# A change to a kernel

A Trainium2 kernel in raw Bass. Each change is traced through the code before it is run; then its result is given, and at the end why.

## The inputs

From the reference program:

~~~python
D_MODEL = 1024
BATCH = 1
SEQ = 256
DEPTH = 2
HEAD_DIM = 64
N_HEADS_TOTAL = D_MODEL // HEAD_DIM
N_HEADS_A = N_HEADS_TOTAL // 4
N_HEADS_B = N_HEADS_TOTAL // 4
N_HEADS_C = N_HEADS_TOTAL // 2
N_KV_C = N_HEADS_C // 4
N_IDX_HEADS = 4
IDX_DIM = HEAD_DIM
TOPK_MAX = 256
WINDOW = 128
BLOCK = 128
ROPE_THETA = 10000.0
NORM_EPS = 1e-6
MIX_WIDTH = N_HEADS_TOTAL * HEAD_DIM
D_FF = -(-8 * D_MODEL // (3 * 256)) * 256
_COLS = (N_HEADS_A * HEAD_DIM, HEAD_DIM, HEAD_DIM,
         N_IDX_HEADS * IDX_DIM, IDX_DIM, N_IDX_HEADS,
         N_HEADS_B * HEAD_DIM, N_HEADS_B * HEAD_DIM, N_HEADS_B * HEAD_DIM,
         N_HEADS_C * HEAD_DIM, N_KV_C * HEAD_DIM, N_KV_C * HEAD_DIM)
IN_COLS = sum(_COLS)
CTX_LEN = 256
GRID_W = 64
EPS = 1e-6
A_HEADS = 4
A_QK = 128
A_V = 256
A_WIDTH = A_HEADS * A_V
A_CHUNK = 64
F_BIAS_LO = 3.0
F_BIAS_HI = 6.0
B_HEADS = 8
B_QK = 64
B_V = 128
B_WIDTH = B_HEADS * B_V
B_QBLOCK = 128
ROPE_AXIS_DIM = B_QK // 2
C_GROUPS = 4
N_BRANCH = 3
def setup_inputs(seed=0):
    out = dict(first_inputs(seed))
    for name, value in second_inputs(seed + 1).items():
        if name != "x":
            out[name + "_2"] = value
    return out
def setup_inputs(seed=0):
    import zlib
    import numpy as np
    out = dict(_drawn_inputs(seed))
    spreads = {}
    factors = {'ln1': 3.11,
     'ln2': 6.24,
     'qn_a': 8.0,
     'kn_a': 8.0,
     'qn_c': 8.0,
     'kn_c': 8.0,
     'sinks': 8.0,
     'g_out': 5.735,
     'norm_w_2': 8.0,
     'b_ada_2': 3.649,
     'a_norm_w_2': 8.0,
     'q_norm_w_2': 8.0,
     'k_norm_w_2': 8.0,
     'lambda_q1_2': 8.0,
     'lambda_k1_2': 8.0,
     'lambda_q2_2': 6.339,
     'lambda_k2_2': 8.0,
     'subln_w_2': 8.0}
    for name, (base, spread) in spreads.items():
        noise = np.random.default_rng([zlib.crc32(name.encode()), seed]).standard_normal(out[name].shape)
        drawn = base * np.exp(spread * noise) if base else spread * noise
        out[name] = jnp.asarray(drawn.astype(out[name].dtype))
    for name, factor in factors.items():
        out[name] = (out[name] * factor).astype(out[name].dtype)
    return out
~~~

## The kernel

This version passes the check below. Parts that the changes do not touch are left out, as marked.

~~~python
import numpy as np
import concourse.bass as bass
from concourse import mybir
from contextlib import ExitStack
P = 128
T = 256
D = 1024
KC = D // P
DEPTH = 2
D_FF = 2816
FC = D_FF // P
BEGUN = 1
# ... lines 13 to 20 left out
SECOND = [("ag", 2), ("aqk", 8), ("av", 8), ("az", 8), ("ao", 8), ("amerge", 16),
# ... lines 22 to 120 left out
def build(nc, stream, mods, consts, consts2, par1, par2, lam, ccols, xT, ctxT, outT):
# ... lines 122 to 134 left out
    WH = sb("WH", [P, 4, KC, P], f32r)
    WL = sb("WL", [P, 4, KC, P], f32r)
# ... lines 137 to 154 left out
    OC = P1[:, :, :].rearrange("p a b -> p (a b)")[:, 0:16 * KC].rearrange("p (i a b) -> p i a b", i=4, a=KC)
# ... lines 156 to 237 left out
    PS = ctx.enter_context(nc.psum_tensor("PS", [P, 8, 512], f32))
# ... lines 239 to 242 left out
    lo_done = [sem("lo_done_dve"), sem("lo_done_pool")]
    unit_done = sem("unit_done")
    bank_read = [sem(f"bank_read{i}") for i in range(4)]
# ... lines 246 to 270 left out
    gprep, gdve, gexp, gturn, uc_done = (sem(n) for n in ("gprep", "gdve", "gexp", "gturn", "uc_done"))
    st_done, nm_full, nms = (sem(n) for n in ("st_done", "nm_full", "nms"))
    qk_hi, v_hi, cm_hi, cm_done = (sem(n) for n in ("qk_hi", "v_hi", "cm_hi", "cm_done"))
# ... lines 274 to 295 left out
    def earlier(u):
        layer = (FIRST_UNITS - DOWN_UNITS + KC) // 4
        done = min(u // FIRST_UNITS, DEPTH)
        return done * layer + (u - done * FIRST_UNITS) // 4
    def evicted(eng, u):
        eng.wait_ge(bank_read[u % 4], earlier(u) + 1)
# ... lines 302 to 362 left out
        parts, last = unit_cuts(l), 8 * per_head(l) - 1
# ... lines 364 to 379 left out
        return {x: n for n, x in enumerate((c, a) for c in range(4) for y, z in cover(d, c, l) for a in range(y, z))}
    def score_at(c, a, l):
        if l:
            return c * 2 * P + (a - 2) * P
        return c * 4 * P + a * P if c < 2 else (c + 2) * 2 * P + (a - 2) * P
    def score_runs(d, l):
        runs = []
        for (c, a), n in cells(d, l).items():
            at = score_at(c, a, l)
            if runs and runs[-1][1] + runs[-1][2] * P == at:
                runs[-1][2] += 1
            else:
                runs.append([n, at, 1])
        return runs
    FLAT = PS[:, :, :].rearrange("p b n -> p (b n)")
    def second_pe(pe, feature_unit, token_pair, units_begun):
        def layer(l):
            st, t0 = stages(l), l * T
            idx = 4 + l
            moving, all_moving, ymoving = H2[:, :, :, t0:], H2, Y2[:, :, :, t0:]
            n = 2 * T - t0
            if l == 0:
                pe.wait_ge(ctx_added, 1)
            pe.wait_ge(sq_added, idx)
            pe.matmul(PS[:, 6, :], ones, SQ2[:, 0, :], start=True, stop=False)
            pe.wait_ge(sq_done, idx * KC + KC)
            pe.matmul(PS[:, 6, :] if l else PS[:, 6, T:2 * T], ones, SQ2[:, KC - 1, :] if l else SQ2[:, KC - 1, T:2 * T],
                      start=False, stop=True).then_inc(sum_done, 1)
            def filler():
                for half in range(2):
                    pe.wait_ge(lo_done[half], st["ag"] + 2)
                pe.matmul(PS[:, (st["ag"] + 1) % 4, 0:P], ident, ident, start=True, stop=True).then_inc(unit_done, 1)
            b = st["aqk"]
            units_begun([(st["ag"], all_moving, 2 * T), (b, moving, n), (b + 1, all_moving, 2 * T)], idx, filler)
            def qk(i, j):
                if j % 2:
                    feature_unit(b, i, j, all_moving, 2 * T)
                else:
                    feature_unit(b, i, j, moving, n)
            for j in range(2, 8):
                qk(0, j)
            token_pair(st["av"], 0, 0, H2, 0, 4)
            pe.wait_ge(gdve, l + 1)
            pe.wait_ge(gexp, l + 1)
            for at, rows in ((0, GI), (32, TG)):
                for d in range(2):
                    for c in range(4):
                        to = at + (4 * d + c) * 4
                        last = pe.transpose(PS[:, 7, to:to + 4], rows[0:4, d, c * P:(c + 1) * P], ident[0:4, 0:4])
            last.then_inc(gturn, 1)
            for j in (2, 4, 6):
# ... lines 431 to 438 stand in the diff
                pe.matmul(PS[:, 6, t0:], PICK[0:64, e // 2:e // 2 + 1].broadcast_to([64, P]), CMX[0:64, e % 2, t0:],
                          start=True, stop=True).then_inc(nm_full, 1)
            def head_scores(h):
                if h:
                    pe.wait_ge(weighted, 8 * l + 2 * h)
                for c in range(4):
                    a = max(2 * l, 2 * (c // 2))
                    at = score_at(c, a, l)
                    out, keys = FLAT[:, at:at + (4 - a) * P], slice(c * P, (c + 1) * P)
                    pe.matmul(out, QKH[:, 2 * h + 1, keys], QKH[:, 2 * h, a * P:], start=True, stop=False)
                    pe.matmul(out, QKH[:, 2 * h + 1, keys], QKL[:, 2 * h, a * P:], start=False, stop=False)
                    last = pe.matmul(out, QKL[:, 2 * h + 1, keys], QKH[:, 2 * h, a * P:], start=False, stop=True)
                last.then_inc(st_done, 1)
            def numerator(e, first):
                h, d = e // 2, e % 2
                at, past = cells(d, l), pairs_past(e, first, l)
                pe.wait_ge(elo, 8 * l + e + 1)
                if pair_bank(e, first, l) == 0:
                    pe.wait_ge(weighted, 8 * l + 8)
                elif past:
                    pe.wait_ge(post_done, past)
                for a in range(first, first + 2):
                    bank = pair_bank(e, first, l) + a - first
                    from_ = [c for c in range(4) if (c, a) in at]
                    for i, c in enumerate(from_):
                        begin, end = i == 0, i == len(from_) - 1
                        high, low = EBH[:, d, at[c, a], :], EBL[:, d, at[c, a], :]
                        pe.matmul(PS[:, bank, 0:T + 2], high, VH[:, c, h, :], start=begin, stop=False)
                        pe.matmul(PS[:, bank, 0:T], high, VL[:, c, h, :], start=False, stop=False)
                        last = pe.matmul(PS[:, bank, 0:T + 2], low, VH[:, c, h, :], start=False, stop=end)
                last.then_inc(num_done, 1)
            def gate_unit(x):
                u = st["az"] + x
                if x >= 2:
                    pe.wait_ge(bank_read[(u - 2) % 4], earlier(u - 2) + 1)
# ... lines 474 to 483 stand in the diff
                    head_scores(e // 2 + 1)
                if e < 7:
                    gate_unit(2 * e + 1)
                if e + 2 < 8:
                    spread(e + 2)
                if l == 0:
                    numerator(e, 2)
            gate_unit(14)
            gate_unit(15)
            pe.wait_ge(post_done, pairs_past(8, 2 * l, l))
            feature_unit(st["amerge"], 0, 0, moving, n)
            for h in range(4):
                pe.wait_ge(heads_normed, 4 * l + h + 1)
                for v in range(2):
                    k = 2 * h + v
                    if k >= 4:
                        pe.wait_ge(gated, 24 * l + k - 3 + BEGUN)
                    for a in range(2 * l, 4):
                        last = pe.transpose(PS[:, turn_banks[k % 4], a * P:(a + 1) * P], HT[:, h, a, v * P:(v + 1) * P], ident)
                    last.then_inc(heads_turned, 1)
            for u in range(st["amerge"] - 4, st["amerge"]):
                pe.wait_ge(bank_read[u % 4], earlier(u) + 1)
            def merge(b, branch, count=16):
                def pair(i, j):
                    if j % 2:
                        feature_unit(b, i, j, ymoving, n, (y_done, (3 * l + branch) * KC))
                    else:
                        feature_unit(b, i, j, moving, n)
                looped(pe, b, count, 4, pair)
            b = st["amerge"]
            for j in range(1, 4):
                if j % 2:
                    feature_unit(b, 0, j, ymoving, n, (y_done, 3 * l * KC))
                else:
                    feature_unit(b, 0, j, moving, n)
            merge(b + 4, 0, 12)
            def query_sums(x):
                evicted(pe, st["bq"] + x)
                for q in range(2 * l, 4):
                    at = 16 * q + 2 * x
                    last = pe.matmul(PS[:, 5, at:at + 2], SQB[:, x % 2, q * P:(q + 1) * P], heads[:, 0::64],
                                     start=True, stop=True)
                last.then_inc(pms, 1)
            def key_sums(x):
                evicted(pe, st["bk"] + x)
                if x == 1:
                    pe.wait_ge(q2_read, l + 1)
                if x >= 2:
                    pe.wait_ge(prs, 8 * l + x - 1)
                pe.matmul(PS[:, 4 + x % 2, :], heads, SQB[:, x % 2, :], start=True, stop=True).then_inc(pms, 1)
            def rotate(x):
# ... lines 535 to 543 left out
            for x in range(8):
                feature_unit(st["bq"], 0, x, moving, n)
# ... lines 546 to 594 left out
            def piece(x, begin, end):
                u = st["bz"] + x
                if begin == 0:
                    for half in range(2):
                        pe.wait_ge(lo_done[half], u + 1)
# ... lines 600 to 602 left out
                for k in range(begin, end):
                    pe.matmul(out, WH[:, u % 4, k, :], moving[:, 0, k, :], start=(k == 0), stop=False)
                    pe.matmul(out, WH[:, u % 4, k, :], moving[:, 1, k, :], start=False, stop=False)
                    last = pe.matmul(out, WL[:, u % 4, k, :], moving[:, 0, k, :], start=False, stop=(k == KC - 1))
                if end == KC:
                    last.then_inc(unit_done, 1)
# ... lines 609 to 619 left out
            for j in range(4):
                pe.wait_ge(bank_read[(st["bz"] + j) % 4], earlier(st["bz"] + j))
# ... lines 622 to 625 left out
            for f in range(len(steps)):
# ... lines 627 to 631 left out
                for x, part in pieces(f, l):
                    piece(x, *unit_cuts(l)[part])
# ... lines 634 to 640 left out
            for j in range(4):
                pe.wait_ge(bank_read[(st["bmerge"] + j) % 4], earlier(st["bmerge"] + j))
# ... lines 643 to 664 left out
            looped(pe, st["cz"], 8, 4, lambda i, j: feature_unit(st["cz"], i, j, moving, n))
            merge(st["cmerge"], 2)
            looped(pe, st["out"], 8, 4, lambda i, j: feature_unit(st["out"], i, j, moving, n, (a_done, l * KC)))
# ... lines 668 to 693 left out
    def second_act(act, done, next_high, high_half, exponentials, sigmoids, gate_functions, inverse_root, chain, root, squared):
        def layer(l):
# ... lines 696 to 707 left out
            def copied(b, dst, lo, scale=1.0):
                def body(i, j):
# ... lines 710 to 713 left out
                    next_high(b, i, j)
                return body
            def values(b):
                def body(j):
                    done(b, 0, j)
                    bank, row = (b + j) % 4, j % 2 * 2
                    act.activation(V2[:, row:row + 2, (j // 2 * 2) * P:(j // 2 * 2 + 2) * P],
                                   PS[:, bank, :].rearrange("p (b c) -> p b c", b=2),
                                   ACT.Copy).then_inc(bank_read[bank], 1)
                    next_high(b, 0, j)
                return body
            def halves(b):
                def body(j):
                    done(b, 0, j)
                    bank = (b + j) % 4
                    if l == 0:
                        act.activation(FOLD[:, j % 4, :], PS[:, bank, T:2 * T], ACT.Copy).then_inc(f_copied, 1)
                    elif j % 2:
                        act.activation(FOLD[:, j % 4, :], PS[:, bank, 0:T], ACT.Copy).then_inc(bank_read[bank], 1)
                    next_high(b, 0, j)
                return body
            u = st["ag"]
            done(u, 0, 0)
            act.activation(GT, PS[:, u % 4, :], ACT.Identity,
                           bias=P2[:, l, PAR2["bif"]:PAR2["bif"] + 1]).then_inc(bank_read[u % 4], 1)
            next_high(u, 0, 0)
            next_high(u, 0, 1)
            act.wait_ge(bank_read[u % 4], earlier(u) + 1)
            for d in range(2):
                ins = act.activation(GI[0:4, d, :], GT[64 * d:64 * d + 4, :], ACT.Copy)
                if d:
                    ins.then_inc(bank_read[(u + 1) % 4], 1)
                chain(act.activation(GF[0:4, d, :], GT[64 * d + 32:64 * d + 36, :], ACT.Copy))
            chain.wait()
            chain(act.activation(CF[0:4, :, :], GF[0:4, :, :], ACT.Abs))
            chain.wait()
            chain(act.activation(CF[0:4, :, :], CF[0:4, :, :], ACT.Exp, scale=-1.0))
            chain.wait()
            act.activation(CF[0:4, :, :], CF[0:4, :, :], ACT.Ln, bias=EPSC[0:4, 1:2]).then_inc(gprep, 1)
            b = st["aqk"]
            for x in range(8):
                done(b, 0, x)
                lo, scale = (0, float(P) ** -0.5) if x % 2 else (t0, 1.0)
                act.activation(QKH[:, x, lo:], PS[:, (b + x) % 4, 0:2 * T - lo], ACT.Copy,
                               scale=scale).then_inc(qk_hi, 1)
                next_high(b, 0, x)
                if x == 7:
                    act.wait_ge(gdve, l + 1)
                    act.activation(CMX[0:4, :, :], CM[0:4, :, :], ACT.Copy).then_inc(cm_hi, 1)
                    act.activation(TG[0:4, :, :], TG[0:4, :, :], ACT.Exp, scale=-1.0).then_inc(gexp, 1)
            b = st["av"]
            for x in range(8):
                done(b, 0, x)
# ... lines 767 to 775 stand in the diff
                    act.wait_ge(nmd, 8 * l + e - 1)
                    act.wait_ge(decayed, 8 * l + e - 1)
                act.activation(NMS[:, e % 2, t0:], PS[:, 6, t0:], ACT.Copy).then_inc(nms, 1)
            def decays(e):
                d, h = e % 2, e // 2
                at = cells(d, l)
                act.wait_ge(nmd, 8 * l + e + 1)
                act.wait_ge(nms, 8 * l + e + 1)
                if e >= 2:
                    act.wait_ge(num_done, pairs_past(e - 1, 2 * l, l))
                for c in range(4):
                    bias = UC[:, 4 * d + c, h:h + 1]
                    if c >= 2 * l:
                        last = act.activation(EBF[:, d, at[c, c], :], NMD[:, d, c * P:(c + 1) * P], ACT.Exp, bias=bias)
                    for y, z in beyond(d, c, l):
                        last = act.activation(EBF[:, d, at[c, y]:at[c, y] + z - y, :].rearrange("p a b -> p (a b)"),
                                              NMS[:, d, y * P:z * P], ACT.Exp, bias=bias)
                last.then_inc(decayed, 1)
            def high(e):
                d, cut = e % 2, slice(0, len(cells(e % 2, l)))
                act.wait_ge(weighted, 8 * l + e + 1)
                act.activation(EBH[:, d, cut, :], EBF[:, d, cut, :], ACT.Copy).then_inc(ehi, 1)
            def gate_unit(x):
                b, k = st["az"], x % 8
                bank = 7 if x % 2 else 3
                done(b, 0, x)
                if x < 8:
                    act.activation(G[:, k, t0:], PS[:, bank, 0:n], ACT.Tanh, scale=0.5).then_inc(sig_done, 1)
                else:
                    act.activation(PS[:, bank, 0:n], PS[:, bank, 0:n], ACT.Tanh, scale=0.5).then_inc(o_sig, 1)
                next_high(b, 0, x)
            def squares(h):
                act.wait_ge(post_done, pairs_past(2 * h + 2, 2 * l, l))
                if h:
                    act.wait_ge(heads_sq, 4 * l + h)
                for a in range(2 * l, 4):
                    ins = act.activation(WASTE[:, a, :], HT[:, h, a, :], ACT.Square, accum_out=MSQ[:, h, a:a + 1])
# ... lines 813 to 818 stand in the diff
                gate_unit(2 * e)
                decays(e + 1)
                high(e + 1)
                gate_unit(2 * e + 1)
                if e + 2 < 8:
                    spread_copy(e + 2)
                if e % 2 == 0 and e:
                    squares(e // 2 - 1)
            squares(3)
            exponentials()
            act.wait_ge(heads_sq, 4 * (l + 1))
            inverse_root(RSQ[:, :, 2 * l:], VSQ[:, :, 2 * l:], MSQ[:, :, 2 * l:], 1.0 / 256, None, heads_rs)
            gate_functions()
            gate_unit(14)
            gate_unit(15)
            sigmoids()
            for k in range(KC):
                act.wait_ge(gated, 24 * l + k + 1 + BEGUN)
                act.activation(Y2[:, 0, k, t0:], G[:, k, t0:], ACT.Copy).then_inc(yhi, 1)
            def z_gate(name, branch):
                b = st[name]
                def body(i, j):
                    done(b, i, j)
                    bank = (b + j) % 4
                    y = 4 * i + ((3 * l + branch) * KC + j)
                    act.activation(SG[:, j % 2, t0:], PS[:, bank, 0:n], ACT.Sigmoid).then_inc(sig_done, 1)
                    next_high(b, i, j)
                    act.wait_ge(gated, y + 1 + BEGUN)
                    act.activation(Y2[:, 0, bass.ds(4 * i + j, 1), t0:], YB[:, bass.ds(4 * i + j, 1), t0:],
                                   ACT.Copy).then_inc(yhi, 1)
                looped(act, b, 8, 4, body)
            def merge(name, branch, last=None):
                b = st[name]
                def body(i, j):
                    bank = (b + j) % 4
                    if j % 2 == 0:
                        done(b, i, j)
                        act.wait_ge(bank_read[(b + j - 1) % 4], i + (earlier(b + j - 1) + 1))
                        act.activation(SG[:, j // 2, t0:], PS[:, bank, 0:n], ACT.Sigmoid).then_inc(bank_read[bank], 1)
                    next_high(b, i, j)
                if last is None:
                    looped(act, b, 16, 4, body)
                    return
                looped(act, b, 12, 4, body)
                for j in range(3):
                    body(3, j)
                for k in range(KC - 1):
                    last(k)
                body(3, 3)
                last(KC - 1)
            merge("amerge", 0)
            exponentials()
            def projected(b, x, dst, lo, gain, place):
# ... lines 872 to 877 left out
                next_high(b, 0, x)
# ... lines 879 to 894 left out
            for j in range(4):
                act.wait_ge(bank_read[(st["bv"] + j) % 4], earlier(st["bv"] + j))
# ... lines 897 to 900 left out
            gate_functions()
# ... lines 902 to 926 left out
            for x in ended(-1, l):
                z_unit(x)
                next_high(st["bz"], 0, x)
# ... lines 930 to 982 left out
            if l == DEPTH - 1:
                for i in range(2):
                    for j in range(4):
                        next_high(st["out"], i, j)
            else:
                for k in range(KC):
                    if k < KC - 1:
                        next_high(st["out"], 0, k)
                    evicted(act, st["out"] + k)
                    squared(XX[:, k, :], SQ2[:, k, :])
                next_high(st["out"], 0, KC - 1)
        for l in range(DEPTH):
            layer(l)
    def second_dve(dve, done, next_low, refine, chain, refined, squares_added):
        def layer(l):
# ... lines 998 to 1014 left out
            for k in range(KC):
                low(k)
            next_low(st["ag"], 0, 0)
            next_low(st["ag"], 0, 1)
            chain(dve.memset(TG[0:4, :, :], 0.0))
            chain(dve.tensor_scalar(CMX[0:64, :, :], NX2[0:64, 0:2, :], 0.0, None, ALU.mult))
            chain(dve.tensor_copy(VH[:, :, :, T:T + 2], ones[:, 0:32].rearrange("p (b h c) -> p b h c", b=4, h=4)))
            chain(dve.tensor_tensor(PICK, ident[:, 0:4], ident[:, 32:36], ALU.add))
            def scan_forward(dst, src, other, op):
                chain.wait()
                chain(dve.tensor_tensor_scan(dst[0:4, 0, :], src[0:4, 0, :], other(slice(0, 2 * T), 0), 0.0, op, op))
            def scan_back(dst, src, other, op):
                chain(dve.tensor_tensor_scan(dst[0:4, 1, 0:T][:, ::-1], src[0:4, 1, 0:T][:, ::-1],
                                             other(slice(0, T), 1)[:, ::-1], 0.0, op, op))
                chain.wait()
                chain(dve.tensor_tensor_scan(dst[0:4, 1, T:][:, ::-1], src[0:4, 1, T:][:, ::-1],
                                             other(slice(T, 2 * T), 1)[:, ::-1], dst[0:4, 1, 0:1], op, op))
            none, same = (lambda cut, d: TG[0:4, d, cut]), (lambda cut, d: GI[0:4, d, cut])
            def gates(x):
                if x == 1:
                    dve.wait_ge(gprep, l + 1)
                    chain.wait()
                    chain(dve.scalar_tensor_tensor(GF[0:4, :, :], GF[0:4, :, :], 0.0, CF[0:4, :, :], ALU.min,
                                                   ALU.subtract))
                    scan_forward(CF, GF, none, ALU.add)
                if x == 2:
                    scan_back(CF, GF, none, ALU.add)
                if x == 3:
                    chain.wait()
                    chain(dve.tensor_tensor(GI[0:4, :, :], GI[0:4, :, :], CF[0:4, :, :], ALU.subtract))
                    scan_forward(CM, GI, same, ALU.max)
                if x == 4:
                    scan_back(CM, GI, same, ALU.max)
                if x == 5:
                    chain.wait()
                    chain(dve.tensor_tensor(TG[0:4, :, :], CF[0:4, :, :], CM[0:4, :, :], ALU.add))
                    chain.wait()
                    dve.tensor_scalar(CM[0:4, :, :], CM[0:4, :, :], -1.0, None, ALU.mult).then_inc(gdve, 1)
            b = st["aqk"]
            for x in range(8):
                lo, scale = (0, float(P) ** -0.5) if x % 2 else (t0, 1.0)
                dve.wait_ge(qk_hi, 8 * l + x + 1)
                dve.scalar_tensor_tensor(QKL[:, x, lo:], PS[:, (b + x) % 4, 0:2 * T - lo], scale,
                                         QKH[:, x, lo:].bitcast(f32), ALU.mult,
                                         ALU.subtract).then_inc(bank_read[(b + x) % 4], 1)
                next_low(b, 0, x)
                gates(x)
            b = st["av"]
            for x in range(8):
                row = x % 2 * 2
                dve.wait_ge(v_hi, 8 * l + x + 1)
# ... lines 1066 to 1072 stand in the diff
                                      ALU.subtract).then_inc(cm_done, 1)
                if x == 3:
                    dve.wait_ge(gturn, l + 1)
                    chain(dve.tensor_copy(EC, PS[:, 7, 32:64].rearrange("p (a b) -> p a b", a=8)))
                    dve.tensor_copy(UC[:, :, :], PS[:, 7, 0:32].rearrange("p (a b) -> p a b", a=8)).then_inc(uc_done, 1)
            def mask(e):
                d = e % 2
                dve.wait_ge(nms, 8 * l + e + 1)
                tri = const("upper" if d else "lower")[:, None, :].broadcast_to([P, 4 - 2 * l, P])
                if e >= 2:
                    dve.wait_ge(decayed, 8 * l + e - 1)
                dve.tensor_tensor(NMD[:, d, t0:].rearrange("p (a b) -> p a b", b=P),
                                  NMS[:, d, t0:].rearrange("p (a b) -> p a b", b=P), tri, ALU.add).then_inc(nmd, 1)
            def weigh(e):
                d, flat = e % 2, EBF[:, e % 2, :, :].rearrange("p a b -> p (a b)")
                dve.wait_ge(decayed, 8 * l + e + 1)
                dve.wait_ge(st_done, 4 * l + e // 2 + 1)
                for at, score, blocks in score_runs(d, l):
                    cut = slice(at * P, (at + blocks) * P)
                    ins = dve.tensor_tensor(flat[:, cut], flat[:, cut], FLAT[:, score:score + blocks * P], ALU.mult)
                ins.then_inc(weighted, 1)
            def low_part(e):
                d, cut = e % 2, slice(0, len(cells(e % 2, l)))
                dve.wait_ge(ehi, 8 * l + e + 1)
                dve.tensor_tensor(EBL[:, d, cut, :], EBF[:, d, cut, :], EBH[:, d, cut, :].bitcast(f32),
                                  ALU.subtract).then_inc(elo, 1)
            def post(e, first):
                d, h, past = e % 2, e // 2, pairs_past(e, first, l)
                sums = PS[:, pair_bank(e, first, l):pair_bank(e, first, l) + 2, :]
                den, r = sums[:, :, T], DEN[:, first:first + 2]
                dve.wait_ge(num_done, past + 1)
                chain(dve.tensor_tensor(r, den, EC[:, 4 * d + first:4 * d + first + 2, h], ALU.max))
                chain.wait()
                chain(dve.scalar_tensor_tensor(r, den, -1.0, r, ALU.mult, ALU.max))
                chain.wait()
                chain(dve.reciprocal(r, r))
                chain.wait()
                if d == 0:
                    dve.tensor_tensor(HT[:, h, first:first + 2, :], sums[:, :, 0:T],
                                      r[:, :, None].broadcast_to([P, 2, T]), ALU.mult).then_inc(post_done, 1)
                    return
                dve.wait_ge(post_done, past)
                for a in range(2):
                    ins = dve.scalar_tensor_tensor(HT[:, h, first + a, :], sums[:, a, 0:T], r[:, a:a + 1],
                                                   HT[:, h, first + a, :], ALU.mult, ALU.add)
                ins.then_inc(post_done, 1)
            def gate_unit(x):
                u, k = st["az"] + x, x % 8
                bank, g = 7 if x % 2 else 3, G[:, x % 8, t0:]
                if x < 8:
                    dve.wait_ge(sig_done, 24 * l + k + 1)
                    ins = dve.scalar_tensor_tensor(g, g, 1.0, PS[:, bank, 0:n], ALU.add, ALU.mult)
                else:
                    dve.wait_ge(o_sig, 8 * l + k + 1)
                    ins = dve.scalar_tensor_tensor(g, PS[:, bank, 0:n], 1.0, g, ALU.add, ALU.mult)
                ins.then_inc(bank_read[u % 4], 1)
                next_low(st["az"], 0, x)
            mask(0)
# ... lines 1131 to 1136 stand in the diff
                weigh(e + 1)
                low_part(e + 1)
                gate_unit(2 * e + 1)
                if e + 2 < 8:
                    mask(e + 2)
                if l == 0:
                    post(e, 2)
            for a in block_pairs(l):
                post(7, a)
            dve.wait_ge(heads_rs, l + 1)
            refine(RSQ[:, :, 2 * l:], VSQ[:, :, 2 * l:])
            for h in range(4):
                for a in range(2 * l, 4):
                    ins = dve.tensor_scalar(HT[:, h, a, :], HT[:, h, a, :], RSQ[:, h, a:a + 1], 0.25, ALU.mult,
                                            ALU.mult)
                ins.then_inc(heads_normed, 1)
            gate_unit(14)
            gate_unit(15)
            def y_low(k):
                dve.wait_ge(yhi, 24 * l + k + 1)
                dve.tensor_tensor(Y2[:, 1, k, t0:], G[:, k, t0:], Y2[:, 0, k, t0:].bitcast(f32),
                                  ALU.subtract).then_inc(y_done, 1)
            for k in range(KC):
                u, at = st["ao"] + k, PAR2["anorm"] + k
                dve.wait_ge(heads_turned, 8 * l + k + 1)
                dve.wait_ge(bank_read[u % 4], earlier(u) + 1)
                turned_in = (4, 5, 6, (st["amerge"] + 2) % 4)[k % 4]
                dve.scalar_tensor_tensor(G[:, k, t0:], PS[:, turned_in, t0:], P2[:, l, at:at + 1], G[:, k, t0:],
                                         ALU.mult, ALU.mult).then_inc(gated, 1)
                if k >= 2:
                    y_low(k - 2)
            y_low(KC - 2)
            y_low(KC - 1)
            def lows(name, count=8):
                b = st[name]
                looped(dve, b, count, 4, lambda i, j: next_low(b, i, j))
            def z_gate(name, branch):
                b = st[name]
                def body(i, j):
                    bank = (b + j) % 4
                    y = 4 * i + ((3 * l + branch) * KC + j)
                    dve.wait_ge(sig_done, y + 1)
                    dve.wait_ge(gated, y + BEGUN)
                    dve.tensor_tensor(SZ[:, 0, t0:], SG[:, j % 2, t0:], PS[:, bank, 0:n], ALU.mult).then_inc(bank_read[bank], 1)
                    dve.wait_ge(bank_read[bank], i + (earlier(b + j) + 1))
                    yb = YB[:, bass.ds(4 * i + j, 1), t0:]
                    dve.tensor_tensor(yb, yb, SZ[:, 0:1, t0:], ALU.mult).then_inc(gated, 1)
                    next_low(b, i, j)
                    dve.wait_ge(yhi, y + 1)
                    dve.tensor_tensor(Y2[:, 1, bass.ds(4 * i + j, 1), t0:], yb,
                                      Y2[:, 0, bass.ds(4 * i + j, 1), t0:].bitcast(f32), ALU.subtract).then_inc(y_done, 1)
                looped(dve, b, 8, 4, body)
            def merge(name, branch, last=None):
                b = st[name]
                def body(i, j):
                    bank = (b + j) % 4
                    if j % 2:
# ... lines 1194 to 1196 left out
                        dve.wait_ge(bank_read[before], i + (earlier(b + j - 1) + 1))
# ... lines 1198 to 1201 left out
                        else:
# ... lines 1203 to 1205 left out
                            dve.wait_ge(bank_read[bank], i + (earlier(b + j) + 1))
                            dve.tensor_tensor(acc, acc, SZ[:, 0:1, t0:], ALU.add).then_inc(acc_done, 1)
                    next_low(b, i, j)
# ... lines 1209 to 1231 left out
            for x in range(8):
                next_low(st["bq"], 0, x)
                if x:
                    rotated(x - 1)
            for x in range(8):
                next_low(st["bk"], 0, x)
# ... lines 1238 to 1249 left out
            for j in range(2):
                next_low(st["bv"], 0, j)
            rotated(15)
            for j in range(2, 8):
                next_low(st["bv"], 0, j)
# ... lines 1255 to 1283 left out
            def folded(j):
                b = st["cu"]
                if l == 0 or j % 2:
                    x = j if l == 0 else j - 1
                    row, cut = (j % 2 * 2 if l == 0 else 2), slice(j // 2 * 2 * P, (j // 2 + 1) * 2 * P)
                    if l:
                        dve.wait_ge(bank_read[(b + j) % 4], earlier(b + j) + 1)
# ... lines 1291 to 1296 left out
                next_low(b, 0, j)
# ... lines 1298 to 1303 left out
            for f in range(len(steps)):
# ... lines 1305 to 1309 left out
                for x in ended(-1, l) if f == 0 else ended_since(f, 2 - l, l):
                    next_low(st["bz"], 0, x)
# ... lines 1312 to 1317 left out
            sums, total_of, spread, var = (OC[:, i, :, 2 * l:] for i in (1, 0, 2, 3))
            chain(dve.scalar_tensor_tensor(spread, total_of, EPS, total_of, ALU.mult, ALU.mult))
            chain.wait()
            dve.scalar_tensor_tensor(var, sums, 1.0 / P, spread, ALU.mult, ALU.add).then_inc(var2, 1)
# ... lines 1322 to 1332 left out
            dve.wait_ge(bank_read[(st["bz"] + 7) % 4], earlier(st["bz"] + 7) + 1)
# ... lines 1334 to 1376 left out
            def residual(i, j, squares=False):
# ... lines 1378 to 1386 left out
                next_low(b, i, j)
# ... lines 1388 to 1398 left out
    def finish(sp):
        for k in range(KC):
            u = stages(DEPTH - 1)["out"] + k
            sp.wait_ge(bank_read[u % 4], earlier(u) + 1)
# ... lines 1403 to 1405 left out
    def _(sp):
# ... lines 1407 to 1422 left out
        def unit(v, i=0):
            for half in range(2):
                g = 2 * v + half
                if g >= 4:
                    behind = 3 if WIDE_FROM + 2 <= v < WIDE_END + 2 else 1
                    sp.wait_ge(lo_done[half], 4 * i + (v - behind))
# ... lines 1429 to 1481 left out
    def _(pool):
# ... lines 1483 to 1496 left out
        def low(u, i=0):
            pool.wait_ge(hi_done, 8 * i + (2 * u + 2))
            pool.tensor_tensor(WL[:, u % 4, cut, :], raw(u, 1),
                               WH[:, u % 4, cut, :].bitcast(f32), ALU.subtract).then_inc(lo_done[1], 1)
# ... lines 1501 to 1534 left out
    def _(pe):
# ... lines 1536 to 1557 left out
        def unit_wait(base, i, j):
            u = base + j
            for half in range(2):
                pe.wait_ge(lo_done[half], 4 * i + (u + 1))
            if u >= 4:
                pe.wait_ge(bank_read[u % 4], i + earlier(u))
            return u
        def feature_unit(base, i, j, moving, n, ready=None, bank=None):
            u = unit_wait(base, i, j)
            for k in range(KC):
# ... lines 1568 to 1570 left out
                pe.matmul(out, WH[:, u % 4, k, :], moving[:, 0, k, :], start=(k == 0), stop=False)
                pe.matmul(out, WH[:, u % 4, k, :], moving[:, 1, k, :], start=False, stop=False)
                last = pe.matmul(out, WL[:, u % 4, k, :], moving[:, 0, k, :], start=False, stop=(k == KC - 1))
            last.then_inc(unit_done, 1)
        def units_begun(group, index, between=None):
            for u, moving, n in group:
                unit_wait(u, 0, 0)
            for k in range(KC):
                pe.wait_ge(nhi_done, index * KC + k + 1)
                for u, moving, n in group:
                    out = PS[:, u % 4, 0:n]
                    pe.matmul(out, WH[:, u % 4, k, :], moving[:, 0, k, :], start=(k == 0), stop=False)
                    pe.matmul(out, WL[:, u % 4, k, :], moving[:, 0, k, :], start=False, stop=False)
            for x, (u, moving, n) in enumerate(group):
                for k in range(KC):
                    if x == 0:
                        pe.wait_ge(norm_done, index * KC + k + 1)
                    last = pe.matmul(PS[:, u % 4, 0:n], WH[:, u % 4, k, :], moving[:, 1, k, :], start=False,
                                     stop=(k == KC - 1))
                last.then_inc(unit_done, 1)
                if x == 0 and between is not None:
                    between()
        def token_pair(base, i, j, still, first, end, ready=None, only=None):
            u, half = base + j, (end - first) // 2
            blocks = range(end - first) if only is None else [only]
            for part in range(2):
                pe.wait_ge(lo_done[part], 4 * i + (u + 2))
            for x in (u, u + 1):
                if x >= 4:
                    pe.wait_ge(bank_read[x % 4], i + earlier(x))
            for b in blocks:
# ... lines 1602 to 1605 left out
                for k in range(KC):
                    if ready is not None:
                        pe.wait_ge(ready[0], ready[1] + k + 1)
                    pe.matmul(out, still[:, 0, k, cut], WH[:, both, k, :], start=(k == 0), stop=False)
                    pe.matmul(out, still[:, 0, k, cut], WL[:, both, k, :], start=False, stop=False)
                    last = pe.matmul(out, still[:, 1, k, cut], WH[:, both, k, :], start=False,
                                     stop=(k == KC - 1))
            if end - first - 1 in blocks:
                last.then_inc(unit_done, 2)
        def down_unit(l, base, i, j):
            u, b = base + j, j // 3
            for half in range(2):
                pe.wait_ge(lo_done[half], 12 * i + (u + 1))
            if j % 3 == 0:
                pe.wait_ge(bank_read[b], i + earlier(base))
            for k in range(KC if j % 3 < 2 else FC - 2 * KC):
                kk = (j % 3) * KC + k
                pe.wait_ge(ff_done, l * FC + kk + 1 + BEGUN)
                pe.matmul(PS[:, b, 0:T], WH[:, u % 4, k, :], HID[:, 0, kk, :], start=(kk == 0), stop=False)
                pe.matmul(PS[:, b, 0:T], WH[:, u % 4, k, :], HID[:, 1, kk, :], start=False, stop=False)
                last = pe.matmul(PS[:, b, 0:T], WL[:, u % 4, k, :], HID[:, 0, kk, :], start=False,
                                 stop=(kk == FC - 1))
            last.then_inc(unit_done, 1)
# ... lines 1629 to 1838 left out
    def _(act):
        chain = Chain(act, act_chain)
        def split_high(u, i, rounds):
            for half in range(2):
                cut = slice(half * KC // 2, (half + 1) * KC // 2)
                raw_wait(act, u, half, 4 * rounds * i)
                act.activation(WH[:, u % 4, cut, :], raw(u, half), ACT.Copy).then_inc(hi_done, 1)
        def high_half(u, half):
            cut = slice(half * KC // 2, (half + 1) * KC // 2)
            raw_wait(act, u, half)
            act.activation(WH[:, u % 4, cut, :], raw(u, half), ACT.Copy).then_inc(hi_done, 1)
        def next_high(base, i, j, rounds=1):
            act.wait_ge(unit_done, 4 * rounds * i + (base + j + 1))
            if isinstance(i, int) and 4 * rounds * i + base + j + 4 >= total:
                return
            split_high(base + j + 4, i, rounds)
        def done(base, i, j, rounds=1):
            act.wait_ge(unit_done, 4 * rounds * i + (base + j + 1))
# ... lines 1857 to 1860 left out
        def gate_functions():
            act.preload_act_table_set("exp_and_others")
# ... lines 1863 to 1901 left out
        def first_layer(l):
# ... lines 1903 to 1910 left out
            for x in range(IN_UNITS):
# ... lines 1912 to 1926 left out
                next_high(base, 0, x)
# ... lines 1928 to 2013 left out
            for k in range(KC):
                if k < KC - 1:
                    next_high(b, 0, k)
                evicted(act, b + k)
                squared(X[:, k, :], SQ[:, k, :])
            next_high(b, 0, KC - 1)
# ... lines 2020 to 2024 left out
            def hidden(i, j):
                done(b2, i, j)
                if j % 2 == 0:
                    act.activation(GATE[:, 0, :], PS[:, j, 0:T], ACT.Sigmoid).then_inc(ffsig, 1)
                    next_high(b2, i, j)
                else:
                    next_high(b2, i, j)
                    act.wait_ge(bank_read[j], i + (earlier(b2 + j) + 1))
# ... lines 2033 to 2042 left out
            for j in range(DOWN_UNITS):
                k = j // 3
                if j < DOWN_UNITS - 1:
                    next_high(b3, 0, j)
                if j % 3 == 0 and l == DEPTH - 1:
                    act.activation(SQ2[:, k, 0:T], XX[:, k, 0:T], ACT.Square).then_inc(ctx_sq, 1)
                if j % 3 == 2:
                    act.wait_ge(bank_read[k % 4], earlier(b3) + k // 4 + 1)
                    squared(X[:, k, :], SQ2[:, k, T:2 * T] if l == DEPTH - 1 else SQ[:, k, :])
            next_high(b3, 0, DOWN_UNITS - 1)
# ... lines 2053 to 2059 left out
        second_act(act, done, next_high, high_half, exponentials, sigmoids, gate_functions, inverse_root, chain, root, squared)
    @block.vector
    def _(dve):
        chain = Chain(dve, dve_chain)
        def split_low(u, i, rounds):
            dve.wait_ge(hi_done, 8 * rounds * i + (2 * u + 1))
            cut = slice(0, KC // 2)
            dve.tensor_tensor(WL[:, u % 4, cut, :], raw(u, 0), WH[:, u % 4, cut, :].bitcast(f32),
                              ALU.subtract).then_inc(lo_done[0], 1)
        def next_low(base, i, j, rounds=1):
            if isinstance(i, int) and 4 * rounds * i + base + j + 4 >= total:
                return
            split_low(base + j + 4, i, rounds)
        def done(base, i, j, rounds=1):
            dve.wait_ge(unit_done, 4 * rounds * i + (base + j + 1))
# ... lines 2075 to 2182 left out
        def first_layer(l):
# ... lines 2184 to 2244 left out
            for x in range(IN_UNITS):
                next_low(base, 0, x)
# ... lines 2247 to 2379 left out
            for k in range(KC):
# ... lines 2381 to 2385 left out
                next_low(b, 0, k)
# ... lines 2387 to 2390 left out
            def hidden(b2, i, j):
                if j % 2 == 0:
                    next_low(b2, i, j)
                else:
# ... lines 2395 to 2400 left out
                    dve.wait_ge(bank_read[j - 1], i + (earlier(b2 + j - 1) + 1))
                    dve.tensor_tensor(GATE[:, 2, :], GATE[:, 1, :], PS[:, j, 0:T], ALU.mult).then_inc(bank_read[j], 1)
                    next_low(b2, i, j)
# ... lines 2404 to 2421 left out
            for j in range(DOWN_UNITS):
# ... lines 2423 to 2429 left out
                next_low(b3, 0, j)
# ... lines 2431 to 2459 left out
        second_dve(dve, done, next_low, refine, chain, refined, squares_added)
# ... lines 2461 to 2468 left out
def _weights(a):
# ... lines 2470 to 2477 left out
    for l in range(DEPTH):
# ... lines 2479 to 2485 left out
        both = np.stack([a["w_gate"][l].reshape(D, FC, P), a["w_up"][l].reshape(D, FC, P)], 2)
        put(both.reshape(D, 2 * D_FF))
        down = _units(a["w_down"][l])
        for n in range(KC):
            for part in range(3):
                piece = down[n][:, part * KC:(part + 1) * KC]
                s[at, :, :piece.shape[1]] = piece
                at += 1
    for l in range(DEPTH):
        w = a["w_in_2"][l]
        cuts = np.cumsum([512, 512, 1024, 16, 1024, 1024, 1024, 1024, 1024, 1024, 1024, 1024])
        aq, ak, av, ag, ao, az, bq, bk, bv, bz, cu, cz, mg = np.split(w, cuts, axis=1)
# ... lines 2498 to 2502 left out
        put(av)
        put(az)
# ... lines 2505 to 2576 left out
~~~

## The check

Each version is built for the chip and then run in the instruction-level simulator with its race detector on. The run must end, and the outputs must be finite and agree with the reference within bounds. A version can fail by a data race, a semaphore race, a deadlock, NaN or inf, wrong values, a read of memory that it has not written, or a refusal by the build. The simulator fills memory that was never written with NaN and refuses most reads of bytes that still belong to an earlier tile. The race detector takes semaphore waits and drains, with what follows from them, as order. Queue order serves between TensorE's matmuls and transposes, except in the row-tile case below; on another engine it does not order a compute instruction's write after an earlier compute instruction's read, whatever the distance. It also counts as data races, when nothing orders them, two engines on one PSUM bank and 32-partition quadrant, reads included; two matmuls from different row tiles of one tiling mode into one bank and quadrant; and two Pool instructions in which different Q7 cores both read or both write the same 16 partitions, the cores being counted from each operand's start partition. A wait on an engine's compute instruction covers its earlier compute instructions. Most reads of SBUF or PSUM bytes last written under another tensor's name are refused, padding included.

## Change 1, to the kernel above

~~~diff
--- before.py
+++ after.py
@@ -431,8 +431,17 @@
                 token_pair(st["av"], 0, j, H2, 0, 4)
             pe.wait_ge(uc_done, l + 1)
             pe.wait_ge(cm_done, l + 1)
-            for j in range(4):
+            def bank_of(j):
                 pe.wait_ge(bank_read[(st["az"] + j) % 4], earlier(st["az"] + j))
+            def gate_begun(ks):
+                u = st["az"]
+                for k in ks:
+                    pe.matmul(PS[:, 3, 0:n], WH[:, u % 4, k, :], moving[:, 0, k, :], start=(k == 0), stop=False)
+                    pe.matmul(PS[:, 3, 0:n], WH[:, u % 4, k, :], moving[:, 1, k, :], start=False, stop=False)
+                    last = pe.matmul(PS[:, 3, 0:n], WL[:, u % 4, k, :], moving[:, 0, k, :], start=False,
+                                     stop=(k == KC - 1))
+                if ks[-1] == KC - 1:
+                    last.then_inc(unit_done, 1)
             def spread(e):
                 if e:
                     pe.wait_ge(nms, 8 * l + e)
@@ -474,10 +483,17 @@
                 feature_unit(u, 0, 0, moving, n, bank=7 if x % 2 else 3)
             turn_banks = (4, 5, 6, (st["amerge"] + 2) % 4)
             spread(0)
+            bank_of(1)
+            for part in range(2):
+                pe.wait_ge(lo_done[part], st["az"] + 1)
+            gate_begun(range(KC // 2))
+            for j in (0, 2, 3):
+                bank_of(j)
             head_scores(0)
             spread(1)
+            gate_begun(range(KC // 2, KC))
             for e in range(8):
-                if e < 7:
+                if 0 < e < 7:
                     gate_unit(2 * e)
                 numerator(e, 2 * l)
                 if e % 2 and e < 7:
@@ -767,9 +783,11 @@
                 row = x % 2 * 2
                 act.activation(VH[:, row:row + 2, x // 2, 0:T], PS[:, (b + x) % 4, :].rearrange("p (b c) -> p b c", b=2),
                                ACT.Copy).then_inc(v_hi, 1)
-                next_high(b, 0, x)
-            act.wait_ge(uc_done, l + 1)
-            gate_functions()
+                if x < 6:
+                    next_high(b, 0, x)
+                if x == 5:
+                    act.wait_ge(uc_done, l + 1)
+                    gate_functions()
             def spread_copy(e):
                 act.wait_ge(nm_full, 8 * l + e + 1)
                 if e >= 2:
@@ -813,6 +831,8 @@
                 ins.then_inc(heads_sq, 1)
             spread_copy(0)
             decays(0)
+            next_high(st["av"], 0, 6)
+            next_high(st["av"], 0, 7)
             spread_copy(1)
             high(0)
             for e in range(7):
@@ -1066,7 +1086,8 @@
                 dve.tensor_tensor(VL[:, row:row + 2, x // 2, :], PS[:, (b + x) % 4, :].rearrange("p (b c) -> p b c", b=2),
                                   VH[:, row:row + 2, x // 2, 0:T].bitcast(f32),
                                   ALU.subtract).then_inc(bank_read[(b + x) % 4], 1)
-                next_low(b, 0, x)
+                if x < 6:
+                    next_low(b, 0, x)
                 if x == 1:
                     dve.wait_ge(cm_hi, l + 1)
                     dve.tensor_tensor(CMX[32:36, :, :], CM[0:4, :, :], CMX[0:4, :, :].bitcast(f32),
@@ -1131,6 +1152,8 @@
             weigh(0)
             mask(1)
             low_part(0)
+            next_low(st["av"], 0, 6)
+            next_low(st["av"], 0, 7)
             for e in range(7):
                 gate_unit(2 * e)
                 post(e, 2 * l)
~~~

### Trace

1. The hunks, in order.
- PE, before `spread`: the four-way `bank_read` loop becomes `bank_of(j)`. A new `gate_begun(ks)` does part of unit `az`+0 in PSUM bank 3 from slot `u % 4` of `WH`/`WL`, and increments `unit_done` only on the last part.
- PE, main order: `spread(0)`, `bank_of(1)`, `lo_done` waits, chunks 0..3, `bank_of(0,2,3)`, `head_scores(0)`, `spread(1)`, chunks 4..7. The loop skips `gate_unit(0)`.
- ACT, `av` loop: `next_high` only for x < 6. The `uc_done` wait and the table preload move to x == 5.
- ACT: `next_high(av,0,6)` and `(av,0,7)` move behind `decays(0)`.
- DVE, `av` loop: `next_low` only for x < 6.
- DVE: `next_low(av,0,6)` and `(av,0,7)` move behind `low_part(0)`.

2. Slots and banks. `earlier` counts per `u % 4`, which presumes first layers of a multiple of four units. `ag` then has residue 0, and 2 + 8 + 8 units put `aqk`, `av` and `az` at residue 2. This agrees with the turn banks `(4, 5, 6, (st["amerge"] + 2) % 4)`, whose last is 0, apart from gate banks 3 and 7. So `az`+0 uses weight slot 2 and `bank_read[2]`, while its output goes to bank 3, whose semaphore is that of `az`+1. The stage table for the rest of layer 1 is left out; the same residue is what the fixed bank 3 in the passing gate code fits.

3. Is bank 3 free at the first half? `av` unit x sits in bank (2+x)%4, so bank 3 holds x = 1 and x = 5. ACT reads x = 5 and increments `v_hi`; DVE waits `v_hi`, reads, and increments `bank_read[3]`. `bank_of(1)` waits `bank_read[3] >= earlier(az+1)`, the count that includes `av`+5. Both reads are covered through DVE's wait. Scores reach `FLAT` columns 0..1535 for l = 0 (c = 3 starts at 5·256 = 1280, 256 wide), which is banks 0, 1, 2. For l = 1 they reach columns 0..1023, banks 0 and 1. Bank 6 takes `spread`. No other engine touches bank 3 until `gate_unit(0)` on ACT, behind `done(b, 0, 0)`.

4. Is the split accumulation sound? Chunk 0 has `start=True`, chunk 7's last matmul has `stop=True`, and everything between is False. The matmuls interleaved are in banks 0, 1, 2 and 6. The Trainium skill's PSUM page says a `first_mm` matmul clears bits only in its own 2 KiB bank and written quadrants, so those starts leave bank 3's partial sum alone. With n = 512 or 256 the output fits one bank.

5. Are the weights ready, and do they stay? The PE waits `lo_done[0]` and `lo_done[1] >= az+1`. DVE made `lo_done[0]` after `hi_done >= 2u+1`; Pool made the other after `2u+2`. That covers both halves of `WH` and `WL` in slot 2. The next writer of slot 2 is `az`+4, through `next_high(az,0,0)`, which waits `unit_done >= az+1`. That value is given only by chunk 7, since `ks[-1]` is 3 in the first call and 7 in the second. `H2` was normed before `units_begun` ended.

6. `spread(0)` now runs before the bank waits. It writes bank 6 and reads `PICK` and `CMX`. `cm_done` follows the DVE write of `CMX[32:36]`, which itself waits `cm_hi` for ACT's rows 0:4; `PICK` and the zeroed rows are earlier DVE work. Bank 6 was last read for the norm sums, whose results the PE already needed through `nhi_done` and `norm_done`. The reader's body is left out, but the chain through those waits stands. The position closes on `cm_done`.

7. Do the scores still have their waits? `head_scores(0)` follows `bank_of` for 0, 2, 3 (semaphores 2, 0, 1), and `bank_of(1)` came earlier, so all four precede it. `QKL` comes from DVE instructions ahead of those increments. The old `feature_unit` for x = 0 waited `lo_done` and `bank_read[2]`; both are performed before the second half.

8. Unit counting. Before the first half, `unit_done` is `az`. Chunk 7 makes it `az`+1. At e = 0 the loop skips `gate_unit(0)`, then issues `numerator(0, ...)` and `gate_unit(1)`, giving `az`+2. At e = 3 units 6 and 7 follow; at e = 6, units 12 and 13; then 14 and 15. Each unit is produced once and in order. `gate_unit(2)` waits `bank_read[2] >= earlier(az)+1`, which DVE's `gate_unit(0)` gives.

9. ACT in the `av` loop. At x = 4 and x = 5 it splits `az`+0 and `az`+1. The wait for `uc_done` at x = 5 needs DVE's x == 3 and `gturn`, issued by the PE after `token_pair(av,0,0)`. DVE's x = 0..3 needs only ACT copies already past, so no cycle forms. Copies x = 6, 7 run under `exp_and_others`; the skill's ScalarE page says copy appears in every set. The removed `next_high` calls also waited `unit_done` up to `av`+8, but `done(b, 0, 7)` still does that before `decays(0)`.

10. ACT's later splits. Slots of `az`+2 and `az`+3 are 0 and 1, last read by `av`+6 and `av`+7; `next_high` waits their `unit_done`. The raw loads need `lo_done >= v-1` at the strictest: `az`+1 and `az`+2, given by `next_low` at x = 4 and 5. Thus neither load needs the delayed DVE calls. The wide staging area and `raw` are left out, and the printed waits are no looser.

11. Is there a cycle at the start? ACT: `spread_copy(0)` needs `spread(0)`; `decays(0)` needs `mask(0)`, which needs `nms`. DVE: `weigh(0)` needs `decayed` and `st_done`; the PE reaches `head_scores(0)` after `lo_done >= az+1` and the four bank counts, all from before. `spread(1)` needs `nms >= 8l+1`, already given by `spread_copy(0)`. ACT passes splits 6 and 7, then `spread_copy(1)`; DVE does `mask(1)`; ACT `high(0)` needs `weighted`; DVE `low_part(0)` needs `ehi`. Then DVE's `next_low` for 6 and 7 finds `hi_done` present. Nothing in this run waits on `lo_done >= az+3`.

12. Who does wait on it? PE `gate_unit(2)` at e = 1, and the load of `az`+4, which ACT's `next_high(az,0,0)` needs. DVE issues both lows before its own `gate_unit(0)`, so they come in time. Later, `az`+5's load needs low `az`+4 from DVE `gate_unit(0)`, which waits `sig_done`; ACT gives that before its `next_high`. The middle trips are unchanged. At the end `gate_unit(14)` and `(15)` keep their old neighbours.

13. Semaphore races: `hi_done` still grows only on ACT in unit order, `lo_done[0]` only on DVE, `unit_done` only on the PE. The next `bank_read[3]` increment after `bank_of(1)` belongs to `az`+1, whose matmuls come later on the PE. No target can be met by another mix.

14. Weighing: the riskiest new access is the first-half write to bank 3 ahead of the other bank waits, closed by `bank_of(1)` on `bank_read[3]`. The next is the late split of `az`+2 and `az`+3, closed by the earlier lows of `az`+0 and `az`+1. No fault was found in the printed lines; what is left is the unseen `raw` aliasing. The forecast is a pass.

Verdict before the run: it passes the check (chance of passing: 88 in 100).

### Result

The version failed with a data race.

~~~text
PsumBankConflict: PSUM bank conflict (core 0): Activation READ(PS) and the earlier PE WRITE(PS) both use PSUM bank 3, partitions 0-31, and nothing orders them: the earlier instruction is PE instruction #10342 and engine Activation is only synchronized with PE instructions through #10334.
Prior Instruction I-11264 :  PE Matmult out=[dt.float32@PS_set+1536:[[4096, 128], [1, 256]]] in=[dt.float32r@AR_set+1280:[[16416, 128], [1, 256]], dt.float32r@WH_set+256:[[4096, 128], [1, 128]]] start_tensor_calc=False stop_tensor_calc=False tile_size=(128, 128) tile_position=(0, 0) 
Current Instruction I-17442 : ACT Activation wait:S[unit_done]>=348 out=[dt.float32r@AR_set+11030:[[16416, 128], [1032, 2], [1, 256]]] in=[dt.float32@PS_set+1536:[[4096, 128], [1, 512]], 0, 1, 0] func=ActivationFunctionType.Copy  update:S[v_hi]++1
~~~

## Trying a fix

The ACT read of bank 3 updates `v_hi`, so it is an `av` copy. The PE write is 256 wide, so l = 1. Its operand `WH_set+256` is slot 0, chunk 2: `st["az"]` has residue 0 there, not the 2 that steps 2 and 3 gave both layers. `av` is eight units earlier and shares it, so bank 3 holds x = 3 and x = 7. The wait `unit_done>=348` fits x = 7, with `av` = 340 and `az` = 348. `bank_of(1)` then waits `bank_read[1]`, and `gate_begun(range(KC // 2))` overwrites bank 3 before the x = 7 copy. Moving the other waits behind it set this off. The repair must first wait for the unit whose residue is 3: j = 1 for residue 2, j = 3 for residue 0. All four must still precede `head_scores(0)`.

~~~diff
--- before.py
+++ after.py
@@ -484,9 +484,9 @@
             turn_banks = (4, 5, 6, (st["amerge"] + 2) % 4)
             spread(0)
-            bank_of(1)
+            bank_of((3 - st["az"]) % 4)
             for part in range(2):
                 pe.wait_ge(lo_done[part], st["az"] + 1)
             gate_begun(range(KC // 2))
-            for j in (0, 2, 3):
+            for j in range(4):
                 bank_of(j)
             head_scores(0)
~~~

In layer 1 the first wait becomes `bank_read[3] >= earlier(az+3)`, which DVE gives after ACT's copy and its own read of `av`+7; layer 0 still waits on j = 1. Those reads need only units the PE has finished, so no cycle forms. Repeating one wait in the loop changes no count. The next `bank_read[3]` increment belongs to a later gate unit, hence no semaphore race. What remains is a second fault in layer 1, such as unseen `raw` aliasing. Chance of passing: 90 in 100.

The patched version passed the check.

The run confirms that in layer 1 the first half unit must follow the reads of `av`+7; it was not run on a chip. This is a cure. In layer 1 the half unit no longer overlaps the last value copies; in layer 0 it still may. "All four must still precede `head_scores(0)`" is too strong: layer 1's scores write only banks 0 and 1. The one repeated wait adds no order.

## Why change 1 failed

The deciding rule is the check's: two engines on one PSUM bank and quadrant need an order. DVE's read of `av`+7 for `VL` is likely just as exposed, though the message does not name it. On a chip, the PSUM page says, such a meeting raises `PSUM_COLLISION` and the read returns wrong data; an early write also loses unread values. Before the change, all four bank waits came first.

The trace in hindsight. Step 2 went wrong. It says `az` is "at residue 2", having counted only from the first layers' end, and carries this to layer 1 because the fixed bank 3 "fits". A fixed output bank says nothing about the residue.

The printed code gives it: `ag` has 2 units, and every other second-layer stage has 8 or 16 by the printed table and loops (the full counts of `cu` and `bmerge` are left out and taken to be 8 and 16), 138 in all. 138 is 2 mod 4, so layer 1 starts two slots on and `az` moves to residue 0. Layer 1's `az` at 348 then puts layer 0's at 210, which is residue 2, as the trace had it for that layer.

Step 3 built on this. Its "`av` unit x sits in bank (2+x)%4" and "`bank_of(1)` waits `bank_read[3]`" hold for layer 0 alone, and so does step 14's "closed by `bank_of(1)` on `bank_read[3]`". Step 3's "No other engine touches bank 3 until `gate_unit(0)`" is false in layer 1, where ACT and DVE still read `av`+7 there. Step 13's "The next `bank_read[3]` increment after `bank_of(1)` belongs to `az`+1" is false there too: it can be the one for `av`+7, and `az`+1 increments `bank_read[1]`.

Other slips of the same kind do no harm. Step 8's `bank_read[2]` for `gate_unit(2)` is `bank_read[0]` in layer 1, step 5's slot 2 is slot 0, step 7's semaphores 2, 0, 1 are 0, 2, 3, step 10's slots 0 and 1 are 2 and 3, and step 2's last turn bank, 0, is 2. The waits behind those steps go by unit number or come before the scores, so they still stand. Step 12 has a slip of another kind: by `sp.wait_ge(lo_done[half], 4 * i + (v - behind))` the load of `az`+5 needs at most `lo_done >= az+4`, which the delayed low of `az`+3 gives. It does not need the low of `az`+4 from DVE's `gate_unit(0)`. This too does no harm, since the true wait is met earlier. The patched version picks its first wait by residue and passed.

To carry over. When a change splits a group of bank waits and moves a write to a fixed PSUM bank between them, work out the unit number modulo the bank count separately for every layer, and check that the wait placed first is the one for that bank in each.
